# A change to a kernel

A Trainium2 kernel in raw Bass. Each change is traced through the code before it is run; then its result is given, and at the end why.

## The inputs

From the reference program:

~~~python
D_MODEL = 1024
BATCH = 1
SEQ = 256
DEPTH = 2
GRID_W = 64
CTX_LEN = 256
N_HEADS = 8
N_KV_HEADS = 2
HEAD_DIM = 64
GROUP = N_HEADS // N_KV_HEADS
WINDOW = 128
BLOCK = 128
ROPE_BASE = 10000.0
ROPE_FREQS = HEAD_DIM // 4
CONF_W = 256
CONF_K = 31
SC_W = 256
SC_K = 3
FN_W = 256
FN_GROUPS = 4
FN_GROUP_W = FN_W // FN_GROUPS
N_BRANCH = 4
Q_W = N_HEADS * HEAD_DIM
KV_W = N_KV_HEADS * HEAD_DIM
IN_SIZES = (Q_W, KV_W, KV_W, 2 * CONF_W, SC_W, SC_W, SC_W, FN_W, N_BRANCH * D_MODEL)
IN_W = Q_W + 2 * KV_W + 2 * CONF_W + 3 * SC_W + FN_W + N_BRANCH * D_MODEL
D_FF = 2816
FFN_K = 3
EPS = 1e-6
NEG_INF = -1e30
kernel_name = "hybrid_parallel_mixer_dit_block"
_drawn_inputs = setup_inputs
def setup_inputs(seed: int = 0) -> dict:
    key = jax.random.key(seed)
    ks = jax.random.split(key, 25)
    D = D_MODEL
    def nrm(k, shape, s):
        return jax.random.normal(k, shape, jnp.float32) * s
    return {
        "x": nrm(ks[0], (BATCH, SEQ, D), 1.0),
        "c": nrm(ks[1], (BATCH, D), 1.0),
        "ctx": nrm(ks[2], (BATCH, CTX_LEN, D), 1.0),
        "c_ctx": nrm(ks[3], (D,), 1.0),
        "w_ada": nrm(ks[4], (DEPTH, D, 6 * D), 0.5 * D ** -0.5),
        "b_ada": nrm(ks[5], (DEPTH, 6 * D), 0.02),
        "g_mix": 1.0 + nrm(ks[6], (DEPTH, D), 0.02),
        "w_in": nrm(ks[7], (DEPTH, D, IN_W), D ** -0.5),
        "attn_sink": nrm(ks[8], (DEPTH, N_HEADS), 1.0),
        "conf_dw_w": nrm(ks[9], (DEPTH, CONF_K, CONF_W), CONF_K ** -0.5),
        "conf_dw_b": nrm(ks[10], (DEPTH, CONF_W), 0.02),
        "conf_ln_g": 1.0 + nrm(ks[11], (DEPTH, CONF_W), 0.02),
        "conf_ln_b": nrm(ks[12], (DEPTH, CONF_W), 0.02),
        "sc_w": nrm(ks[13], (DEPTH, SC_K, SC_W), SC_K ** -0.5),
        "w_br_attn": nrm(ks[14], (DEPTH, Q_W, D), Q_W ** -0.5),
        "w_br_conf": nrm(ks[15], (DEPTH, CONF_W, D), CONF_W ** -0.5),
        "w_br_sconv": nrm(ks[16], (DEPTH, SC_W, D), SC_W ** -0.5),
        "w_br_fourier": nrm(ks[17], (DEPTH, FN_W, D), FN_W ** -0.5),
        "w_out": nrm(ks[18], (DEPTH, D, D), D ** -0.5),
        "g_ffn": 1.0 + nrm(ks[19], (DEPTH, D), 0.02),
        "w_up": nrm(ks[20], (DEPTH, D, 2 * D_FF), D ** -0.5),
        "ffn_dw_w": nrm(ks[21], (DEPTH, FFN_K, D_FF), FFN_K ** -0.5),
        "ffn_dw_b": nrm(ks[22], (DEPTH, D_FF), 0.02),
        "w_down": nrm(ks[23], (DEPTH, D_FF, D), D_FF ** -0.5),
        "g_final": 1.0 + nrm(ks[24], (D,), 0.02),
    }
def setup_inputs(seed=0):
    import zlib
    import numpy as np
    out = dict(_drawn_inputs(seed))
    spreads = {}
    factors = {'ctx': 3.307,
     'g_mix': 4.827,
     'attn_sink': 8.0,
     'conf_dw_b': 64.0,
     'conf_ln_g': 200.0,
     'conf_ln_b': 200.0,
     'g_ffn': 20.199,
     'ffn_dw_b': 29.533,
     'g_final': 23.077}
    for name, (base, spread) in spreads.items():
        noise = np.random.default_rng([zlib.crc32(name.encode()), seed]).standard_normal(out[name].shape)
        drawn = base * np.exp(spread * noise) if base else spread * noise
        out[name] = __import__('jax').numpy.asarray(drawn.astype(out[name].dtype))
    for name, factor in factors.items():
        out[name] = (out[name] * factor).astype(out[name].dtype)
    return out
~~~

## The kernel

This version passes the check below. Parts that the changes do not touch are left out, as marked.

~~~python
from contextlib import ExitStack
import concourse.bass as bass
from concourse import mybir
F32 = mybir.dt.float32
F32R = mybir.dt.float32r
BF16 = mybir.dt.bfloat16
ALU = mybir.AluOpType
ACT = mybir.ActivationFunctionType
AX = mybir.AxisListType
P = 128
D = 1024
DEPTH = 2
SEQ = 256
CTX = 256
KD = D // P
N_HEADS = 8
HEAD = 64
Q_W, KV_W = 512, 128
# ... lines 19 to 24 left out
NT = SEQ + CTX
PAD = (CONF_K - 1) // 2
SLOTS = 4
# ... lines 28 to 35 left out
for _name, _count, _tiles in PHASES:
    START[_name] = len(SIZE)
    LEN[_name] = _count
    SIZE += [_tiles] * _count
PER_LAYER = len(SIZE)
# ... lines 41 to 45 left out
FIRST_SLOTS = 6
FIRST_LEAD = AHEAD + 1
FIRST_LAG = [0, 0, 1, 2]
LAST_LATE, LAST_LAG = ("dn0", "dn1"), 3
POS = {_g: _p for _p, _g in enumerate(ORDER)}
REDUCE = {START["in"] + 16 if _g == 2 else ADA_START[_g] + 10 + (4 <= _g < 8) + (_g == 5): _g for _g in ADA_START}
# ... lines 52 to 58 stand in the diff
    if _n - AHEAD in ADA_AT:
        FILLS.append(("ada", ADA_AT[_n - AHEAD]))
PLACE = {_f: _p for _p, _f in enumerate(FILLS)}
def ada_vectors(a):
    return 2 if a < ADA_L or a % ADA_L < 16 else 1
# ... lines 64 to 70 left out
for _name, _n in [("cc", 2 * KD), ("b_ada", DEPTH * ADA_L), ("g_mix", DEPTH * KD), ("g_ffn", DEPTH * KD),
                  ("g_final", KD), ("sink", DEPTH * N_HEADS), ("conf_w", DEPTH * TAPS), ("conf_b", DEPTH * 2),
                  ("ln_g", DEPTH * 2), ("ln_b", DEPTH * 2), ("sc_w", DEPTH * 2 * SC_K),
                  ("ffn_w", DEPTH * 2 * HALF_FF * 3), ("ffn_b", DEPTH * 2 * HALF_FF), ("eps", 1), ("one", 1)]:
    VEC[_name] = _at
# ... lines 76 to 82 stand in the diff
NMAT = _at
SQUARED = {1: 0, 2: 8, 3: 16, 4: 23}
SUMMED = {1: 0, 2: 7, 3: 14, 4: 20}
MEAN_IN, SPREAD_IN = 5, 10
def normed(r, s):
    return (2 * r if r < 4 else 7) + s + 1
class Step:
    def __init__(self, n, idx, i=None):
        self.n, self.idx, self.i = n, idx, i
# ... lines 92 to 98 left out
def walk(eng, layer, name, step, lead=0, skip=0, keep=0):
# ... lines 100 to 105 left out
    for idx in range(lead, min(skip * SLOTS, count)):
# ... lines 107 to 112 left out
    for idx in range(max(lead, groups * SLOTS), count):
        step(Step(first + idx, idx))
def program(nc, io):
    ctx = ExitStack()
    with ctx:
# ... lines 118 to 134 left out
        X = place("X", [KD, NT])
# ... lines 136 to 146 left out
        k_all = place("k", [NT])
        v = place("v", [NT // P, KV_W])
# ... lines 149 to 154 left out
        sqa = place("sqa", [NT])
        mat = place("mat", [NMAT])
# ... lines 157 to 161 left out
        nsink = place("nsink", [DEPTH * N_HEADS])
# ... lines 163 to 173 left out
        hid_lo = at("hid_lo", [HALF_FF, NT], F32R, y_off + 4 * HALF_FF * NT)
        x_in = at("x_in", [KD, NT], F32, q_off)
        ada_first = at("ada_first", [FIRST_SLOTS, KD, 2 * P], F32, y_off)
        assert y_off + 4 * FIRST_SLOTS * KD * 2 * P <= q_off + 4 * 5 * NT
        pc = at("pc", [2, NT], F32, y_off + 4 * 16 * NT)
# ... lines 179 to 184 stand in the diff
        assert 4 * NT * 4 <= 4 * 2 * KD * P
        x_g = at("x_g", [KD, SEQ], F32, h_off)
        y_out = at("y_out", [2, D], F32, h_off + 4 * KD * NT)
        psA = [ctx.enter_context(nc.psum_tensor(f"psA{b}", [P, 512], F32)) for b in range(4)]
        psB = [ctx.enter_context(nc.psum_tensor(f"psB{b}", [P, 512], F32)) for b in range(4)]
        def reduce_bank(n):
            if n < START["fn"]:
                return psB[0]
            return psB[n % 2 + (2 if START["cf"] <= n < START["out"] else 0)]
        spread_bank = [psB[3], psB[0]]
        out_bank = psB[2]
        last_bank = [psB[2], psB[1]]
        row_bank = [psB[1], psB[2], psB[3], psA[0]]
        def gate_bank(layer, n):
            return psA[2 * layer + n % 2]
        def mix_bank(layer, n):
            return psB[1] if layer and n % 2 else psB[3]
        def turn_bank(layer, half):
            return psB[0 if layer else half]
# ... lines 204 to 207 left out
        def sem(name):
            return ctx.enter_context(nc.semaphore(name))
        raw_full = [sem(f"raw_full{s}") for s in range(SLOTS)]
        first_in = [sem(f"first_in{c}") for c in range(KD)]
        first_mm, first_row, first_turn, first_mod, wide_zero = map(sem, (
            "first_mm", "first_row", "first_turn", "first_mod", "wide_zero"))
        first_sq, first_sum = sem("first_sq"), sem("first_sum")
        mats_late = sem("mats_late")
        x_full = [sem(f"x_full{j}") for j in range(4)]
        mats_in, vecs_in, x_again, stored = map(sem, ("mats_in", "vecs_in", "x_again", "stored"))
        band_in, band_done, gated = map(sem, ("band_in", "band_done", "gated"))
        head_done, rest_done = sem("head_done"), sem("rest_done")
        chunk_done = sem("chunk_done")
        evac = sem("evac")
        ada_acc, reduced = sem("ada_acc"), sem("ada_reduced")
        folded, v_mm, v_done, spread, sq_last, half_done, x_half = map(sem, (
            "folded", "v_mm", "v_done", "spread", "sq_last", "half_done", "x_half"))
        tap_pool = sem("tap_pool")
# ... lines 226 to 233 stand in the diff
        tap, ln_mean, ln_xc, ln_sq, ln_var, ln_root, ln_inv, ln_n, ln_silu, ln_head, ln_rest = map(sem, (
            "tap", "ln_mean", "ln_xc", "ln_sq", "ln_var", "ln_root", "ln_inv", "ln_n", "ln_silu", "ln_head",
            "ln_rest"))
        m_sum, m_head, m_rest = map(sem, ("m_sum", "m_head", "m_rest"))
        cv, silu, hid_head, hid_rest, fin = map(sem, ("cv", "silu", "hid_head", "hid_rest", "fin"))
        fin_act, x_scaled, x_scaled_last, rows = map(sem, ("fin_act", "x_scaled", "x_scaled_last", "rows"))
        def M(name, n=128, off=0):
            return mat[:, MAT[name] + off:MAT[name] + off + n]
# ... lines 242 to 245 left out
        def streams(layer):
            return 2 if layer == 0 else 1
# ... lines 248 to 261 left out
        def batches(layer):
            return [(s, qi, t) for qi in range(2) for t in range(4) for s in range(streams(layer))]
# ... lines 264 to 280 left out
        def _(sp):
            sp.dma_start(vec[:, :], io["vec"]).then_inc(vecs_in, 16)
            def slot_free(p, shift=0):
                if p >= SLOTS:
                    item, m = FILLS[p - SLOTS]
                    if item == "w":
                        sp.wait_ge(rest_done, m + 1 + shift)
                    else:
                        sp.wait_ge(ada_acc, ADA_STEPS[m])
            def load_ada(a):
                p = PLACE[("ada", a)]
                slot_free(p)
# ... lines 293 to 299 stand in the diff
                if c >= FIRST_SLOTS:
# ... lines 301 to 307 stand in the diff
                    src = io[f"w_{name}{layer}"]
                    def load(st):
                        if st.n < FIRST_LEAD:
                            return
                        p = PLACE[("w", st.n)]
                        slot_free(p, 0 if st.i is None else SLOTS * st.i)
                        dst = raw[:, p % SLOTS, 0:tiles * P]
                        if st.i is None:
                            sp.dma_start(dst, src[st.idx]).then_inc(raw_full[p % SLOTS], 16)
                            if st.n - AHEAD in ADA_AT:
                                load_ada(ADA_AT[st.n - AHEAD])
                        else:
                            sp.dma_start(dst, src[bass.ds(st.up(st.idx), 1)].rearrange("a p n -> p (a n)"))\
                                .then_inc(raw_full[p % SLOTS], 16)
                    walk(sp, layer, name, load, skip=LEN[name] if layer == 0 or name == "in" else 0)
                    if layer == 0 and name == "cf":
                        sp.wait_ge(chunk_done, START["fn"] + 1)
                        sp.wait_ge(tap, CONF_K)
                        sp.wait_ge(tap_pool, POOL_STEPS)
                        sp.wait_ge(o_mm, NB[0])
                        sp.wait_ge(evac, START["at"] + LEN["at"])
                        sp.dma_start(x_in[:, :, :], io["x"]).then_inc(x_again, 16)
            for piece in range(4):
                side, t = divmod(piece, 2)
                sp.wait_ge((fin, fin_act)[t], side + 1)
                sp.dma_start(io["out"][t, :, 512 * side:512 * side + 512], y_out[:, t, 512 * side:512 * side + 512])\
                    .then_inc(stored, 16)
            sp.wait_ge(stored, 16 * 4)
        @block.gpsimd
        def _(pool):
            pool.memset(csil_wide[:, :, :], 0.0).then_inc(wide_zero, 1)
            pool.memset(glu[:, :, :, :], 0.0).then_inc(pads, 1)
            pool.wait_ge(first_mm, KD)
            pool.memset(cx[:, :, :, :], 0.0).then_inc(pads, 1)
            for layer in range(DEPTH):
                if layer:
                    pool.wait_ge(chunk_done, PER_LAYER)
                    pool.memset(cx[:, :, :, :], 0.0).then_inc(pads, 1)
                    pool.memset(glu[:, :, :, :], 0.0).then_inc(pads, 1)
                S = streams(layer)
                T = SEQ * S
                n0 = layer * PER_LAYER
                part = both(sqb[:, 0:T], T)
                s0 = 12 * layer
                pool.wait_ge(evac, n0 + 12)
                for c in range(2):
                    w = 3 * (2 * layer + c)
                    u = both(pc[:, c, 0:T], T)
                    for step in range(6):
# ... lines 357 to 359 left out
                        if step == 5:
                            op = pool.tensor_tensor(u, u, both(pb(layer, c), T), ALU.mult)
                        elif step in (0, 1, 3):
                            op = pool.tensor_scalar(part if step else u, cx[:, c, 0:S, tap3:tap3 + SEQ],
                                                    V("sc_w", w + tap3), 0.0, ALU.mult, ALU.add)
                        else:
                            op = pool.tensor_tensor(u, u, part, ALU.add)
                        op.then_inc(sc_step, 1)
                dst = both(acc[:, 1, 0:T], T)
                c0 = POOL_STEPS * layer
                pool.wait_ge(sc_step, s0 + 12)
                pool.wait_ge(evac, n0 + LEN["in"])
                for j in range(CONF_K):
                    w = V("conf_w", TAPS * layer + CONF_K + j)
                    src = glu[:, 1, 0:S, j:j + SEQ]
                    if j == 0:
                        pool.tensor_scalar(dst, src, w, V("conf_b", 2 * layer + 1), ALU.mult, ALU.add)\
# ... lines 377 to 379 left out
                    pool.tensor_scalar(part, src, w, 0.0, ALU.mult, ALU.add).then_inc(tap_pool, 1)
                    pool.wait_ge(tap_pool, c0 + 2 * j + 1)
                    pool.tensor_tensor(dst, dst, part, ALU.add).then_inc(tap_pool, 1)
                def add(n, idx, o, src):
                    pool.wait_ge(evac, n + idx + 1)
                    dst = branch_sum(layer, o)
                    pool.tensor_tensor(dst, dst, src[:, 0:T], ALU.add).then_inc(m_sum, 1)
# ... lines 387 to 393 left out
                for f in range(2):
                    p0 = HALF_FF * (2 * layer + f)
                    def hidden_rest(st):
                        if st.idx % 2:
                            pair, b = st.idx // 2, (st.idx // 2) % 2
                            pool.wait_ge(hid_head, st.up(p0 + pair + 1, 2))
                            dst = hid_lo[:, bass.ds(st.up(pair, 2), 1), 0:T].rearrange("p a t -> p (a t)")
                            src = hid_hi[:, bass.ds(st.up(pair, 2), 1), 0:T].rearrange("p a t -> p (a t)")
# ... lines 402 to 409 left out
        def _(pe):
# ... lines 411 to 513 left out
            def mean_square(r, s):
                if s:
                    pe.wait_ge(root, normed(r, 0))
                for last, squares in enumerate((sqa, sqb)):
# ... lines 518 to 521 left out
                    for b in range(2 * s, 2 * s + 2):
                        mm = pe.matmul(psB[0][:, b:b + 1], squares[:, b * P:(b + 1) * P], M("mean")[:, 0:1],
                                       start=(not last and b == 2 * s), stop=bool(last), skip_group_check=True)
                mm.then_inc(stat, 1)
            def spread_inverse(r, s):
                pe.wait_ge(inv, normed(r, s))
                for b in range(2 * s, 2 * s + 2):
                    mm = pe.matmul(spread_bank[s][:, b * P:(b + 1) * P], root_col[:, b:b + 1].to_broadcast([P, P]),
                                   M("ident"), start=True, stop=True)
# ... lines 531 to 534 left out
            pe.wait_ge(mats_in, 16)
            pe.wait_ge(first_sum, KD - 1)
            for b in range(4):
                mm = pe.matmul(psB[0][:, b:b + 1], sqa[:, b * P:(b + 1) * P], M("mean")[:, 0:1], start=True, stop=True)
            mm.then_inc(stat, 2)
            pe.wait_ge(inv, 2)
            for b in range(4):
                mm = pe.matmul(spread_bank[b // 2][:, b * P:(b + 1) * P], root_col[:, b:b + 1].to_broadcast([P, P]),
                               M("ident"), start=True, stop=True)
# ... lines 544 to 560 left out
                            mm.then_inc(chunk_done, 1)
                    if j == 0 and at_ + 1 < KD:
                        turn_first(at_ + 1)
            for layer in range(DEPTH):
                n0 = layer * PER_LAYER
# ... lines 566 to 572 stand in the diff
                            mm = pe.matmul(psB[tb][:, c * 256:(c + 1) * 256], f_in(layer, c)[:, tb * P:(tb + 1) * P],
                                           M("chan", 256), start=True, stop=True)
                        mm.then_inc(fc_mm, 1)
                def fourier_positions():
                    pe.wait_ge(fc, fc0 + T // P)
                    for s in range(streams(layer)):
                        for c in range(2):
                            out = psB[2 * s + c][:, 0:SEQ]
                            for h in range(2):
                                mid = f_mid(layer, 2 * s + h)
                                for part in range(2):
                                    mm = pe.matmul(out, mid[:, c, part * P:(part + 1) * P],
                                                   M("pos", SEQ, 512 * h + 256 * part),
                                                   start=(h == 0 and part == 0), stop=(h == 1 and part == 1))
                            mm.then_inc(fn_mm, 1)
                if layer:
                    lead(layer, "in", T, KD, h_hi, h_lo, (h_rest, 32 * layer), 2 * layer)
                for idx in range(AHEAD if layer else FIRST_LEAD, LEN["in"]):
                    st = Step(n0 + idx, idx)
                    reduce_in_front(st)
                    begin(st)
                    both_streams = idx in (12, 13)
                    if both_streams:
                        pe.wait_ge(h_rest, 32 * layer + 16)
# ... lines 597 to 614 stand in the diff
                        fourier_positions()
                    if idx == 15:
                        pe.wait_ge(evac, n0 + 14)
                        for b in range(NT // P):
                            mm = pe.transpose(psB[2][:, b * P:(b + 1) * P], tmp[1][:, b * P:(b + 1) * P], M("ident"))
                        mm.then_inc(v_mm, 1)
                un, b0 = batches(layer), B0[layer]
                def scores(k):
# ... lines 623 to 625 left out
                    if k == 0:
                        pe.wait_ge(rope, 15 * (layer + 1))
                        pe.wait_ge(v_done, layer + 1)
                        pe.wait_ge(evac, n0 + 16)
# ... lines 630 to 632 left out
                    for half in range(2):
                        rows = slice(64 * half, 64 * half + 64)
                        mm = pe.matmul(score_bank(layer, half)[:, 0:nk * P], q[rows, t, q0:q0 + P],
                                       k_all[rows, k0 * P:(k0 + nk) * P], start=True, stop=True)
# ... lines 637 to 642 left out
                def turn(k, half):
# ... lines 644 to 648 left out
                    for b in range(wide(layer, k) // P):
                        mm = pe.transpose(turn_bank(layer, half)[:, b * P:(b + 1) * P],
                                          prob2[:, half, b * P:(b + 1) * P], M("ident"))
# ... lines 652 to 673 left out
                def merge(st, hi, lo, tiles, place, mix, wait):
# ... lines 675 to 682 left out
                    for c in range(tiles):
                        mm = product(mix[:, 0:T], st, KD + c, hi[:, c, 0:T], lo[:, c, 0:T],
                                     c == 0, c == tiles - 1)
                    mm.then_inc(chunk_done, 1)
                for idx in range(LEN["fn"]):
                    st = Step(n0 + START["fn"] + idx, idx)
                    pe.wait_ge(sigd, 34 * layer + 2 + max(idx - 1, 0))
                    pe.wait_ge(evac, n0 + LEN["in"] - (2 if idx == 0 else 0))
                    merge(st, y_hi[:, 0:2, :], y_lo[:, 0:2, :], 2, idx, mix_bank(layer, st.n),
                          [(fn_rest, fc0 + 2 * streams(layer)), (evac, st.n - layer)])
# ... lines 693 to 801 left out
            def turn_rows(kk, t):
# ... lines 803 to 806 left out
                mm = pe.transpose(row_bank[2 * (kk // 4) + t][:, (kk % 4) * P:(kk % 4 + 1) * P],
                                  x_g[:, kk, t * P:(t + 1) * P], M("ident"))
# ... lines 809 to 812 left out
            final_mean(sqa, False)
# ... lines 814 to 823 left out
        def _(act):
            def head(st, tiles):
# ... lines 826 to 832 left out
                act.activation(w_hi[:, s, 0:tiles * P], raw[:, r, 0:tiles * P], ACT.Copy).then_inc(head_done, 1)
# ... lines 834 to 837 left out
            def square(count, o, T, direct, before):
# ... lines 839 to 842 left out
                src = X[:, o, 0:T] if isinstance(o, int) else X[:, bass.ds(o, 1), 0:T].rearrange("p a t -> p (a t)")
                act.activation((sqa if direct else sqb)[:, 0:T], src, ACT.Square).then_inc(sq_done, 1)
# ... lines 845 to 855 left out
            def norm_root(r, s):
                act.wait_ge(stat, normed(r, s))
                act.activation(root_col[:, 2 * s:2 * s + 2], psB[0][:, 2 * s:2 * s + 2], ACT.Sqrt,
# ... lines 859 to 876 left out
                        if norm_streams(r) > 1 and s == 0 and kk == 5:
                            norm_root(r, 1)
                        shifted_head(layer, which, s, kk)
            def shifted_head(layer, which, s, kk):
                cols = slice(s * SEQ, (s + 1) * SEQ)
# ... lines 882 to 887 stand in the diff
            act.wait_ge(wide_zero, 1)
            act.activation(csil_wide[:, :, 0:2], vec[:, VEC["cc"]:VEC["cc"] + 2 * KD].rearrange("p (k c) -> p k c", c=2),
                           ACT.Silu).then_inc(csil_done, 1)
            square_buf = [sqa, tmp[0], tmp[1], sqb]
            for kk in range(KD):
# ... lines 893 to 900 left out
            act.activation(root_col[:, :], psB[0][:, 0:4], ACT.Sqrt, bias=V("eps", 0)).then_inc(root, 2)
            for ahead in range(2):
                head(Step(ahead - AHEAD, 0), 8)
            for c in range(KD):
# ... lines 905 to 909 left out
                act.activation(ada_sum[:, c % 2, 0:2 * P], psB[1][:, 0:2 * P], ACT.Copy).then_inc(first_row, 1)
                for s in range(2):
                    cols = slice(s * SEQ, (s + 1) * SEQ)
                    act.wait_ge(ht, 2 * c + s + 1)
                    act.activation(h_hi[:, c, cols], tmp[c % 2][:, cols], ACT.Identity,
                                   bias=mod[:, 0, c, s:s + 1]).then_inc(h_head, 1)
            for layer in range(DEPTH):
                n0 = layer * PER_LAYER
                T = SEQ * streams(layer)
                if layer:
                    norm(layer, 0)
                for idx in range(LEN["in"]):
                    st = Step(n0 + idx, idx)
                    if st.n:
# ... lines 924 to 929 stand in the diff
                        act.wait_ge(band_in, 16)
                        act.activation(band[:, 2, :], M("ident"), ACT.Copy).then_inc(band_done, 1)
                        act.activation(band[:, 0:2, :], acc[:, 0, 0:2 * P].rearrange("p (m n) -> p m n", m=2), ACT.Copy)\
                            .then_inc(band_done, 1)
                    if idx == 11:
                        for tb in range(T // P):
                            act.wait_ge(fc_mm, fc0 + tb + 1)
                            act.activation(f_mid(layer, tb), psB[tb][:, :].rearrange("p (c n) -> p c n", c=2),
                                           ACT.Copy).then_inc(fc, 1)
                    if idx == 13:
                        for j in range(2 * streams(layer)):
                            s, c = divmod(j, 2)
                            act.wait_ge(fn_mm, fc0 + j + 1)
                            act.activation(y_hi[:, c, s * SEQ:(s + 1) * SEQ], psB[j][:, 0:SEQ], ACT.Copy)\
                                .then_inc(fn_head, 1)
                    if idx in (14, 16):
                        act.wait_ge(chunk_done, st.n + 1)
                        act.activation(sig[(idx - 14) // 2][:, 0:T], psA[st.slot][:, 0:T], ACT.Sigmoid)\
# ... lines 948 to 951 left out
                def weigh(k, half):
# ... lines 953 to 956 left out
                    act.activation(prob2[:, half, 0:wide(layer, k)], score_bank(layer, half)[:, 0:wide(layer, k)],
                                   ACT.Exp, bias=small[:, b % 2, 1, half:half + 1], scale=HEAD ** -0.5,
# ... lines 959 to 993 left out
                def gate(name, b, place=None):
                    def step(st):
# ... lines 996 to 1002 left out
                        sg = (sig if b == 3 else gsig)[st.n % 2]
# ... lines 1004 to 1021 left out
                for idx in range(LEN["at"]):
# ... lines 1023 to 1030 left out
                    if idx == 7:
                        act.wait_ge(ln_var, layer + 1)
                        act.activation(sqb[:, 0:T], psB[0][:, 0:T], ACT.Sqrt, bias=V("eps", 0),
                                       scale=float(D // CONF_W)).then_inc(ln_root, 1)
# ... lines 1035 to 1069 left out
                for f in range(2):
                    p0 = HALF_FF * (2 * layer + f)
                    def hidden_head(n, pair, b):
                        act.wait_ge(evac, n)
                        dst = hid_hi[:, bass.ds(pair, 1), 0:T].rearrange("p a t -> p (a t)")
                        act.activation(dst, sig[b][:, 0:T], ACT.Copy).then_inc(hid_head, 1)
                    def lift(st):
# ... lines 1077 to 1086 left out
                        else:
                            act.wait_ge(evac, st.up(st.n))
                            act.activation(tmp[b][:, 0:T], tmp[b][:, 0:T], ACT.Silu).then_inc(silu, 1)
# ... lines 1090 to 1096 left out
            act.wait_ge(inv, normed(2 * DEPTH, 0))
            for side in range(2):
                act.wait_ge(rows, 2 * side + 2)
# ... lines 1100 to 1102 left out
        def _(dve):
            def rest(st, tiles):
# ... lines 1105 to 1109 left out
                dve.tensor_tensor(w_lo[:, s, 0:tiles * P], raw[:, r, 0:tiles * P],
                                  w_hi[:, s, 0:tiles * P].bitcast(F32), ALU.subtract).then_inc(rest_done, 1)
            def size(st, name):
                return SIZE[START[name]] if st.i is not None else SIZE[(st.n + AHEAD) % PER_LAYER]
            def ada_step(a):
# ... lines 1115 to 1122 left out
                for vv in range(ada_vectors(a)):
                    w, dst, c = raw[:, p % SLOTS, 0:KD * P], ada_sum[:, vv, :], csil[:, kk, vv:vv + 1]
# ... lines 1125 to 1165 left out
            def add_square(count, T):
                r, o = divmod(count, 8)
                if 0 < o < 7:
# ... lines 1169 to 1171 left out
                    dve.tensor_tensor(sqa[:, 0:T], sqa[:, 0:T], sqb[:, 0:T], ALU.add).then_inc(sq_sum, 1)
            def add_stream_square(r, s):
# ... lines 1174 to 1176 left out
                dve.tensor_tensor(sqa[:, cols], sqa[:, cols], sqb[:, cols], ALU.add).then_inc(sq_sum, 1)
# ... lines 1178 to 1196 left out
            def inverse_root(r, s):
                dve.wait_ge(root, normed(r, s))
                dve.reciprocal(root_col[:, 2 * s:2 * s + 2], root_col[:, 2 * s:2 * s + 2]).then_inc(inv, 1)
# ... lines 1200 to 1221 left out
            def scaled(layer, which, s, kk):
# ... lines 1223 to 1225 left out
                dve.scalar_tensor_tensor(tmp[kk % 2][:, cols], X[:, kk, cols], gsc[:, which, s, kk:kk + 1],
                                         spread_bank[s][:, cols], ALU.mult, ALU.mult).then_inc(ht, 1)
            def shifted_rest(layer, which, s, kk):
                r, cols = 2 * layer + which, slice(s * SEQ, (s + 1) * SEQ)
                dve.wait_ge(h_head, 16 * r + KD * s + kk + 1)
                dve.scalar_tensor_tensor(h_lo[:, kk, cols], tmp[kk % 2][:, cols], mod[:, layer, 24 * which + kk, s:s + 1],
                                         h_hi[:, kk, cols].bitcast(F32), ALU.add, ALU.subtract).then_inc(h_rest, 1)
# ... lines 1233 to 1238 left out
            for kk in range(1, KD):
# ... lines 1240 to 1242 left out
                dve.tensor_tensor(sqa[:, 0:NT], sqa[:, 0:NT], square_buf[1 + (kk - 1) % 3][:, 0:NT], ALU.add)\
                    .then_inc(first_sum, 1)
            dve.wait_ge(root, 2)
            dve.reciprocal(root_col[:, :], root_col[:, :]).then_inc(inv, 2)
# ... lines 1247 to 1249 left out
            for c in range(KD):
                dve.wait_ge(first_turn, c + 1)
                dve.tensor_scalar(mod[:, 0, c, :], psB[2][:, 0:2], V("b_ada", c), None, ALU.add)
                dve.tensor_scalar(gsc[:, 0, :, c], psB[2][:, 2:4], first_bias[:, c:c + 1], V("g_mix", c),
                                  ALU.add, ALU.mult).then_inc(first_mod, 1)
# ... lines 1255 to 1257 left out
                for s in range(2):
                    cols = slice(s * SEQ, (s + 1) * SEQ)
                    dve.scalar_tensor_tensor(tmp[c % 2][:, cols], X[:, c, cols], gsc[:, 0, s, c:c + 1],
                                             spread_bank[s][:, cols], ALU.mult, ALU.mult).then_inc(ht, 1)
                for s in range(2):
                    cols = slice(s * SEQ, (s + 1) * SEQ)
                    dve.wait_ge(h_head, 2 * c + s + 1)
                    dve.scalar_tensor_tensor(h_lo[:, c, cols], tmp[c % 2][:, cols], mod[:, 0, c, s:s + 1],
                                             h_hi[:, c, cols].bitcast(F32), ALU.add, ALU.subtract).then_inc(h_rest, 1)
                if c < 2:
                    rest(Step(c + 2 - AHEAD, 0), 8)
            for layer in range(DEPTH):
                n0 = layer * PER_LAYER
                S = streams(layer)
# ... lines 1272 to 1274 left out
                dve.wait_ge(pads, 2 * (layer + 1))
                for idx in range(LEN["in"]):
                    st = Step(n0 + idx, idx)
# ... lines 1278 to 1284 left out
                    if idx == 13:
                        for j in range(2 * S):
                            s, c = divmod(j, 2)
                            dve.wait_ge(fn_head, 4 * layer + j + 1)
                            dve.tensor_tensor(y_lo[:, c, s * SEQ:(s + 1) * SEQ], psB[j][:, 0:SEQ],
                                              y_hi[:, c, s * SEQ:(s + 1) * SEQ].bitcast(F32), ALU.subtract)\
                                .then_inc(fn_rest, 1)
# ... lines 1292 to 1299 left out
                    elif idx in (7, 9):
                        c = (idx - 7) // 2
                        dve.wait_ge(evac, st.n)
                        dve.tensor_tensor(cx[:, c, 0:S, 1:1 + SEQ], both(ps[:, 0:T], T), both(pc[:, c, 0:T], T),
                                          ALU.mult).then_inc(evac, 1)
                    elif idx in (10, 11):
                        dve.tensor_copy(pb(layer, idx - 10), ps[:, 0:T]).then_inc(evac, 1)
                    elif idx == 12:
                        dve.tensor_copy(k_all[:, :], ps[:, :]).then_inc(evac, 1)
                    elif idx == 13:
                        dve.tensor_copy(tmp[1][:, :], ps[:, :]).then_inc(evac, 1)
                    elif idx in (15, 17):
                        c = (idx - 15) // 2
                        dve.wait_ge(sigd, 34 * layer + c + 1)
                        dve.tensor_tensor(glu[:, c, 0:S, PAD:PAD + SEQ], both(ps[:, 0:T], T),
                                          both(sig[c][:, 0:T], T), ALU.mult).then_inc(evac, 2)
                    if layer and idx < KD:
                        shifted_rest(layer, 0, 1, idx)
# ... lines 1318 to 1335 stand in the diff
                    w = V("conf_w", TAPS * layer + j)
                    src, dst = glu[:, 0, 0:S, j:j + SEQ], both(acc[:, 0, 0:T], T)
                    if j == 0:
                        dve.wait_ge(evac, n0 + LEN["in"])
                        op = dve.tensor_scalar(dst, src, w, V("conf_b", 2 * layer), ALU.mult, ALU.add)
                    else:
                        dve.wait_ge(tap, CONF_K * layer + j)
                        op = dve.scalar_tensor_tensor(dst, src, w, dst, ALU.mult, ALU.add)
                    op.then_inc(tap, 1)
                un, b0 = batches(layer), B0[layer]
                def peak(k):
# ... lines 1347 to 1349 left out
                    sink = nsink[:, layer * N_HEADS + t:layer * N_HEADS + t + 5:4]
# ... lines 1351 to 1355 left out
                    dve.scalar_tensor_tensor(sm[:, 1, :], sm[:, 0, :], -HEAD ** -0.5, sink, ALU.mult, ALU.min)\
# ... lines 1357 to 1359 left out
                def weight_sum(k):
# ... lines 1361 to 1363 left out
                    dve.tensor_tensor(sm[:, 4, :], sm[:, 2, :], sm[:, 3, :], ALU.add).then_inc(den, 1)
# ... lines 1365 to 1372 left out
                def branch(name, b, place=None):
                    def step(st):
# ... lines 1375 to 1397 left out
                        sg = (sig if b == 3 else gsig)[st.n % 2][:, 0:T]
                        ps = (psB[st.n % 2] if b == 3 else mix_bank(layer, st.n))[:, 0:T]
                        if b == 0:
                            t = branch_sum(layer, o)
                        else:
                            t = (tmp if b == 3 else gtmp)[st.n % 2][:, 0:T]
# ... lines 1404 to 1406 left out
                        dve.scalar_tensor_tensor(t, sg, 1.0, ps, ALU.add, ALU.mult).then_inc(evac, 1)
# ... lines 1408 to 1415 left out
                def merged_rest(o):
                    dve.wait_ge(m_head, 8 * layer + o + 1)
                    dve.scalar_tensor_tensor(mg_lo[:, o, 0:T], branch_sum(layer, o), 0.5,
                                             mg_hi[:, o, 0:T].bitcast(F32), ALU.mult, ALU.subtract).then_inc(m_rest, 1)
# ... lines 1420 to 1424 left out
                for idx in range(LEN["at"]):
# ... lines 1426 to 1456 left out
                    if idx == 4:
                        dve.wait_ge(ln_mean, layer + 1)
                        for c in range(2):
                            dve.scalar_tensor_tensor(acc[:, c, 0:T], psB[2][:, 0:T], -float(D // CONF_W),
                                                     acc[:, c, 0:T], ALU.mult, ALU.add).then_inc(ln_xc, 1)
# ... lines 1462 to 1468 left out
                def residual(name, which, r, ada_col):
                    def step(st):
# ... lines 1471 to 1475 left out
                        for s in range(S):
# ... lines 1477 to 1479 left out
                            if st.i is None:
                                dst, src = X[:, st.idx, cols], old[:, st.idx, cols]
                                g = mod[:, layer, ada_col + st.idx, s:s + 1]
                            else:
                                dst = X[:, bass.ds(o, 1), cols].rearrange("p a t -> p (a t)")
                                src = dst
                                g = mod[:, layer, bass.ds(o + ada_col, 1), s:s + 1].rearrange("p a b -> p (a b)")
                            op = dve.scalar_tensor_tensor(dst, bank[:, cols], g, src, ALU.mult, ALU.add)
# ... lines 1488 to 1493 left out
                def all_residuals(name, r, ada_col):
                    sts = [Step(n0 + START[name] + idx, idx) for idx in range(LEN[name])]
# ... lines 1496 to 1501 left out
                for f in range(2):
                    p0 = HALF_FF * (2 * layer + f)
                    def lift(st):
# ... lines 1505 to 1508 left out
                        if st.idx % 2 == 0:
                            w = 3 * p0 + 3 * pair
                            c0 = 2 * p0 + 2 * pair
                            t3, p3 = both(tmp[b][:, 0:T], T), both(ps, T)
                            dve.wait_ge(cv, st.up(c0 + 1, 4))
                            dve.scalar_tensor_tensor(t3[:, :, 1:SEQ], p3[:, :, 0:SEQ - 1], Vd("ffn_w", st.up(w, 6)),
                                                     t3[:, :, 1:SEQ], ALU.mult, ALU.add).then_inc(cv, 1)
                            dve.wait_ge(cv, st.up(c0 + 2, 4))
                            dve.scalar_tensor_tensor(t3[:, :, 0:SEQ - 1], p3[:, :, 1:SEQ],
                                                     Vd("ffn_w", st.up(w + 2, 6)), t3[:, :, 0:SEQ - 1],
                                                     ALU.mult, ALU.add).then_inc(evac, 1)
                        else:
# ... lines 1521 to 1523 left out
                            dve.tensor_tensor(sig[b][:, 0:T], ps, tmp[b][:, 0:T], ALU.mult).then_inc(evac, 1)
# ... lines 1525 to 1533 left out
            dve.tensor_scalar(x_g[:, KD - 1, :], X[:, KD - 1, 0:SEQ], V("g_final", KD - 1), None, ALU.mult)\
                .then_inc(x_scaled_last, 1)
            inverse_root(2 * DEPTH, 0)
            dve.wait_ge(inv, normed(2 * DEPTH, 0))
            for side in range(2):
                dve.wait_ge(rows, 2 * side + 1)
                dve.tensor_scalar(y_out[:, 0, 512 * side:512 * side + 512], row_bank[2 * side][:, :],
                                  root_col[:, 0:1], None, ALU.mult).then_inc(fin, 1)
def constants():
    import numpy as np
    m = np.zeros((P, NMAT), np.float64)
    def put(name, a, off=0):
        m[:a.shape[0], MAT[name] + off:MAT[name] + off + a.shape[1]] = a
# ... lines 1547 to 1559 stand in the diff
    put("chan", np.kron(np.eye(2), np.sin(ang)), 128)
    n = np.arange(SEQ)
    ang = 2 * np.pi * (np.outer(n, n) % SEQ) / SEQ
    scale = 1.0 / np.sqrt(SEQ * 64)
    for h in range(2):
        put("pos", np.cos(ang)[h * P:(h + 1) * P] * scale, 512 * h)
        put("pos", -np.sin(ang)[h * P:(h + 1) * P] * scale, 512 * h + 256)
    m = m.astype(np.float32)
    inv = np.float32(10000.0) ** (-np.arange(16, dtype=np.float32) / np.float32(16))
    pos = np.stack([n // 64, n % 64]).astype(np.float32)
# ... lines 1570 to 1578 stand in the diff
    import concourse.bacc as bacc
    from concourse.bass_utils import run_bass_kernel_spmd as run
    a = {name: np.asarray(x) for name, x in inputs.items()}
    def tiles(w):
        kk, mm = w.shape
        return w.reshape(kk // P, P, mm // P, P).transpose(2, 0, 1, 3)
    def chunks(t):
        n, c = t.shape[:2]
        return np.ascontiguousarray(t.transpose(0, 2, 1, 3).reshape(n, P, c * P))
    def channels(x):
        return x.T.reshape(-1, P, x.shape[0]).transpose(1, 0, 2)
    arrays = {"mat": constants()}
    i = np.arange(P)
    arrays["band"] = np.concatenate([np.where(i[None, :] <= i[:, None], 0.0, -1e30),
                                     np.where(i[None, :] >= i[:, None], 0.0, -1e30)], axis=1).astype(np.float32)
    heads = np.concatenate([np.arange(HEAD) + HEAD * h for t in range(4) for h in (t, t + 4)])
    arrays["x"] = np.ascontiguousarray(np.concatenate([channels(a["x"][0]), channels(a["ctx"][0])], axis=2))
    vec = np.zeros((P, NVEC), np.float32)
    def put(name, cols, off=0):
        vec[:, VEC[name] + off:VEC[name] + off + cols.shape[1]] = cols
    put("cc", np.stack([a["c"][0].reshape(KD, P), a["c_ctx"].reshape(KD, P)], 2).transpose(1, 0, 2).reshape(P, -1))
    put("b_ada", a["b_ada"].reshape(-1, P).T)
    put("g_mix", a["g_mix"].reshape(-1, P).T)
    put("g_ffn", a["g_ffn"].reshape(-1, P).T)
    put("g_final", a["g_final"].reshape(-1, P).T)
    put("sink", np.broadcast_to(a["attn_sink"].reshape(1, -1), (P, DEPTH * N_HEADS)))
    put("conf_w", a["conf_dw_w"].reshape(DEPTH, CONF_K, 2, P).transpose(3, 0, 2, 1).reshape(P, -1))
    put("conf_b", a["conf_dw_b"].reshape(-1, P).T)
    put("ln_g", a["conf_ln_g"].reshape(-1, P).T)
    put("ln_b", a["conf_ln_b"].reshape(-1, P).T)
    put("sc_w", a["sc_w"].reshape(DEPTH, SC_K, 2, P).transpose(3, 0, 2, 1).reshape(P, -1))
    put("ffn_w", a["ffn_dw_w"].reshape(DEPTH, 3, 2 * HALF_FF, P).transpose(3, 0, 2, 1).reshape(P, -1))
    put("ffn_b", a["ffn_dw_b"].reshape(-1, P).T)
# ... lines 1612 to 1614 left out
    arrays["w_ada"] = np.ascontiguousarray(a["w_ada"].reshape(DEPTH, KD, P, 6, D).transpose(0, 3, 1, 2, 4)
                                           .reshape(-1, P, D))
    arrays["w_first"] = np.ascontiguousarray(a["w_ada"][0].reshape(KD, P, 6, KD, P)[:, :, 0:2]
                                             .transpose(3, 1, 0, 2, 4).reshape(KD, P, -1))
    for layer in range(DEPTH):
# ... lines 1620 to 1626 stand in the diff
        br = [tiles(a["w_br_attn"][layer][heads]), tiles(a["w_br_conf"][layer]), tiles(a["w_br_sconv"][layer]),
              tiles(a["w_br_fourier"][layer])]
        for name, b in (("fn", 3), ("sc", 2), ("cf", 1)):
            arrays[f"w_{name}{layer}"] = chunks(np.concatenate([gates[b], br[b]], axis=1))
        at_chunks = [gates[0][2 * g + part] if part < 2 else np.concatenate([br[0][2 * g], br[0][2 * g + 1]])
                     for g, part in AT_ORDER]
        arrays[f"w_at{layer}"] = chunks(np.stack(at_chunks))
        arrays[f"w_out{layer}"] = chunks(tiles(a["w_out"][layer]))
        up = tiles(a["w_up"][layer]).reshape(2, 2, HALF_FF, KD, P, P)
        down = tiles(a["w_down"][layer])
        for f in range(2):
            arrays[f"w_up{f}{layer}"] = chunks(up[:, f].transpose(1, 0, 2, 3, 4).reshape(2 * HALF_FF, KD, P, P))
            arrays[f"w_dn{f}{layer}"] = chunks(down[:, f * HALF_FF:(f + 1) * HALF_FF])
    nc = bacc.Bacc("TRN2", target_bir_lowering=False, num_devices=1)
    io = {name: nc.dram_tensor(name, x.shape, F32, kind="ExternalInput").ap() for name, x in arrays.items()}
    io["out"] = nc.dram_tensor("out", (SEQ // P, P, D), F32, kind="ExternalOutput").ap()
    program(nc, io)
    r = run(nc, [arrays], core_ids=[0])
    return np.ascontiguousarray(r.results[0]["out"].reshape(1, SEQ, D))
~~~

## The check

Each version is built for the chip and then run in the instruction-level simulator with its race detector on. The run must end, and the outputs must be finite and agree with the reference within bounds. A version can fail by a data race, a semaphore race, a deadlock, NaN or inf, wrong values, a read of memory that it has not written, or a refusal by the build. The simulator fills memory that was never written with NaN and refuses most reads of bytes that still belong to an earlier tile.

## Change 1, to the kernel above

~~~diff
--- before.py
+++ after.py
@@ -52,7 +52,8 @@
 ADA_END = {ADA_START[_g] + 8: _g for _g in ADA_START}
 ADA_AT = {ADA_START[_g] + _k: 8 * _g + _k for _g in ADA_START for _k in range(8)}
 assert len(ADA_AT) == DEPTH * ADA_L - ADA_A and max(REDUCE) < PER_LAYER - 1
-ROT_AT = {5: 0, 6: 1, 7: 2, 8: 3, 14: 4}
+ROPE_AT = {5: 0, 6: 1, 7: 2, 8: 3, 14: 4}
+SWAP_AT = {2: 0, 3: 1, 4: 2, 5: 3, 13: 4}
 FILLS = []
 for _n in range(TOTAL):
     FILLS.append(("w", _n))
@@ -76,7 +77,7 @@
     _at += _n
 NVEC = _at
 MAT, _at = {}, 0
-for _name, _n in [("ident", 128), ("mean", 128), ("fold", 32), ("rot", 128), ("chan", 256), ("pos", 1024),
+for _name, _n in [("ident", 128), ("mean", 128), ("fold", 32), ("chan", 256), ("pos", 1024),
                   ("cos", 256), ("sin", 256)]:
     MAT[_name] = _at
     _at += _n
@@ -179,6 +180,7 @@
         cx = at("cx", [2, 2, SEQ + 2], F32, y_off + 4 * 18 * NT)
         tmp = [at(f"tmp{b}", [NT], F32, t_off + 4 * NT * b) for b in range(2)]
         sig = [at(f"sig{b}", [NT], F32, t_off + 4 * NT * (2 + b)) for b in range(2)]
+        swap = [sig[j // 2][:, SEQ * (j % 2):SEQ * (j % 2 + 1)] for j in range(4)] + [sqa[:, 0:SEQ]]
         qsig = [q[:, b, :] for b in range(2)]
         gtmp = [at(f"gtmp{b}", [NT], F32, sum_off + 4 * NT * b) for b in range(2)]
         gsig = [at(f"gsig{b}", [NT], F32, sum_off + 4 * NT * (2 + b)) for b in range(2)]
@@ -226,8 +228,8 @@
         csil_done, nsink_done, mod_done, gsc_done = map(sem, ("csil_done", "nsink_done", "mod_done", "gsc_done"))
         sq_done, sq_sum, stat, root, inv, ht, h_head, h_rest = map(sem, (
             "sq_done", "sq_sum", "stat", "root", "inv", "ht", "h_head", "h_rest"))
-        pads, rot, rope, fc_mm, fc, fn_mm, fn_head, fn_rest = map(sem, (
-            "pads", "rot", "rope", "fc_mm", "fc", "fn_mm", "fn_head", "fn_rest"))
+        pads, swapped, rope, fc_mm, fc, fn_mm, fn_head, fn_rest = map(sem, (
+            "pads", "swapped", "rope", "fc_mm", "fc", "fn_mm", "fn_head", "fn_rest"))
         sc_step, sc_head, sc_rest, sigd = map(sem, ("sc_step", "sc_head", "sc_rest", "sigd"))
         s_mm, negm, expd, den, pn, t_mm, pt, o_mm, o_head, o_rest = map(sem, (
             "s_mm", "negm", "expd", "den", "pn", "t_mm", "pt", "o_mm", "o_head", "o_rest"))
@@ -293,7 +295,7 @@
                 sp.dma_start(raw[:, p % SLOTS, 0:KD * P], io["w_ada"][a]).then_inc(raw_full[p % SLOTS], 16)
             for j in range(4):
                 sp.dma_start(X[:, 2 * j:2 * j + 2, :], io["x"][:, 2 * j:2 * j + 2, :]).then_inc(x_full[j], 16)
-            sp.dma_start(mat[:, 0:MAT["rot"]], io["mat"][:, 0:MAT["rot"]]).then_inc(mats_in, 16)
+            sp.dma_start(mat[:, 0:MAT["chan"]], io["mat"][:, 0:MAT["chan"]]).then_inc(mats_in, 16)
             for c in range(KD):
                 for n in ([0, 1], [2], [3])[c] if c < 3 else []:
                     sp.dma_start(raw[:, n, 0:KD * P], io["w_in0"][n]).then_inc(raw_full[n], 16)
@@ -301,7 +303,7 @@
                     sp.wait_ge(first_mm, c - FIRST_SLOTS + 1)
                 sp.dma_start(ada_first[:, c % FIRST_SLOTS, :, :].rearrange("p k n -> p (k n)"), io["w_first"][c])\
                     .then_inc(first_in[c], 16)
-            sp.dma_start(mat[:, MAT["rot"]:NMAT], io["mat"][:, MAT["rot"]:NMAT]).then_inc(mats_late, 16)
+            sp.dma_start(mat[:, MAT["chan"]:NMAT], io["mat"][:, MAT["chan"]:NMAT]).then_inc(mats_late, 16)
             sp.dma_start(acc[:, 0, 0:2 * P], io["band"]).then_inc(band_in, 16)
             for layer in range(DEPTH):
                 for name, _, tiles in PHASES:
@@ -566,7 +568,8 @@
                 T = SEQ * streams(layer)
                 fc0 = 4 * layer
                 def fourier_channels():
-                    pe.wait_ge(rope, 15 * layer + 12)
+                    if layer == 0:
+                        pe.wait_ge(mats_late, 16)
                     pe.wait_ge(evac, n0 + 6)
                     for tb in range(T // P):
                         for c in range(2):
@@ -597,18 +600,6 @@
                     cols = NT if both_streams else T
                     from_h(st, cols, psA[st.slot][:, 0:cols]).then_inc(chunk_done, 1)
                     reduction_read(st, 1)
-                    if idx in ROT_AT:
-                        j = ROT_AT[idx]
-                        if layer == 0 and j == 0:
-                            pe.wait_ge(mats_late, 16)
-                        pe.wait_ge(evac, n0 + (j if j < 4 else 12) + 1)
-                        if j >= 2:
-                            pe.wait_ge(rope, 15 * layer + 3 * (j - 2) + 1)
-                        if j == 4:
-                            pe.wait_ge(fn_rest, fc0 + 2 * streams(layer))
-                        src = q[:, j, 0:SEQ] if j < 4 else k_all[:, 0:SEQ]
-                        pe.matmul(psB[1 + 2 * (j % 2)][:, 0:SEQ], M("rot"), src, start=True, stop=True)\
-                            .then_inc(rot, 1)
                     if idx == 10:
                         fourier_channels()
                     if idx == 12:
@@ -882,6 +873,12 @@
                 act.wait_ge(ht, 16 * (2 * layer + which) + KD * s + kk + 1)
                 act.activation(h_hi[:, kk, cols], tmp[kk % 2][:, cols], ACT.Identity,
                                bias=mod[:, layer, 24 * which + kk, s:s + 1]).then_inc(h_head, 1)
+            def swap_halves(n0, j):
+                act.wait_ge(evac, n0 + (j if j < 4 else 12) + 1)
+                src = q[:, j, 0:SEQ] if j < 4 else k_all[:, 0:SEQ]
+                for quarter in range(4):
+                    act.dma_start(swap[j][32 * quarter:32 * quarter + 32, :],
+                                  src[32 * (quarter ^ 1):32 * (quarter ^ 1) + 32, :]).then_inc(swapped, 16)
             act.wait_ge(vecs_in, 16)
             act.activation(csil[:, :, :].rearrange("p k c -> p (k c)"), vec[:, VEC["cc"]:VEC["cc"] + 2 * KD],
                            ACT.Silu)
@@ -924,6 +921,8 @@
                         head(st, size(st, layer, "in"))
                     if layer and idx < KD:
                         shifted_head(layer, 0, 1, idx)
+                    if idx in SWAP_AT:
+                        swap_halves(n0, SWAP_AT[idx])
                     fc0 = 4 * layer
                     if layer == 0 and idx == 8:
                         act.wait_ge(mats_late, 16)
@@ -1318,18 +1317,17 @@
                     if idx == 16:
                         dve.wait_ge(v_mm, layer + 1)
                         dve.tensor_copy(v[:, :, :].rearrange("p b n -> p (b n)"), psB[2][:, :]).then_inc(v_done, 1)
-                    if idx in ROT_AT:
-                        j = ROT_AT[idx]
+                    if idx in ROPE_AT:
+                        j = ROPE_AT[idx]
                         dst = q[:, j, 0:SEQ] if j < 4 else k_all[:, 0:SEQ]
                         r = 15 * layer + 3 * j
-                        dve.wait_ge(rot, 5 * layer + j + 1)
-                        if j >= 2:
-                            dve.wait_ge(rope, r - 3)
-                        dve.tensor_tensor(tmp[j % 2][:, 0:SEQ], psB[1 + 2 * (j % 2)][:, 0:SEQ], M("sin", SEQ),
-                                          ALU.mult).then_inc(rope, 1)
+                        if layer == 0 and j == 0:
+                            dve.wait_ge(mats_late, 16)
+                        dve.wait_ge(swapped, 64 * (5 * layer + j + 1))
+                        dve.tensor_tensor(swap[j], swap[j], M("sin", SEQ), ALU.mult).then_inc(rope, 1)
                         dve.tensor_tensor(dst, dst, M("cos", SEQ), ALU.mult).then_inc(rope, 1)
                         dve.wait_ge(rope, r + 2)
-                        dve.tensor_tensor(dst, dst, tmp[j % 2][:, 0:SEQ], ALU.add).then_inc(rope, 1)
+                        dve.tensor_tensor(dst, dst, swap[j], ALU.add).then_inc(rope, 1)
                     if layer == 0:
                         ada_behind(st)
                 def conv_tap(j):
@@ -1547,13 +1545,6 @@
     put("ident", np.eye(P))
     put("mean", np.full((P, P), 1.0 / D))
     put("fold", np.tile(np.eye(32), (4, 1)))
-    r = np.zeros((P, P))
-    for g in range(P // 32):
-        for j in range(16):
-            a, b = 32 * g + j, 32 * g + 16 + j
-            r[b, a] = -1.0
-            r[a, b] = 1.0
-    put("rot", r)
     c = np.arange(64)
     ang = 2 * np.pi * np.outer(c, c) / 64
     put("chan", np.kron(np.eye(2), np.cos(ang)))
@@ -1570,9 +1561,10 @@
     a = np.zeros((64, SEQ), np.float32)
     for axis in range(2):
         for half in range(2):
-            a[axis * 32 + half * 16:axis * 32 + half * 16 + 16] = pos[axis][None, :] * inv[:, None]
+            a[half * 32 + axis * 16:half * 32 + axis * 16 + 16] = pos[axis][None, :] * inv[:, None]
     m[:, MAT["cos"]:MAT["cos"] + SEQ] = np.tile(np.cos(a), (2, 1))
-    m[:, MAT["sin"]:MAT["sin"] + SEQ] = np.tile(np.sin(a), (2, 1))
+    side = np.where(np.arange(P) % 64 < 32, -1.0, 1.0)[:, None].astype(np.float32)
+    m[:, MAT["sin"]:MAT["sin"] + SEQ] = np.tile(np.sin(a), (2, 1)) * side
     return m
 def kernel(**inputs):
     import numpy as np
@@ -1620,7 +1612,8 @@
         w = a["w_in"][layer]
         at = np.cumsum([0, Q_W, KV_W, KV_W, 2 * CONF_W, SC_W, SC_W, SC_W, FN_W])
         wq, wk, wv, wcf, wb, wc, wx, wf = (tiles(w[:, s:e]) for s, e in zip(at[:-1], at[1:]))
-        wq = tiles(w[:, heads])
+        wq = tiles(w[:, heads].reshape(D, N_HEADS, 2, 2, HEAD // 4).swapaxes(2, 3).reshape(D, -1))
+        wk = tiles(w[:, Q_W:Q_W + KV_W].reshape(D, KV_W // HEAD, 2, 2, HEAD // 4).swapaxes(2, 3).reshape(D, -1))
         gates = tiles(w[:, at[-1]:]).reshape(4, KD, KD, P, P)
         arrays[f"w_in{layer}"] = chunks(np.concatenate(
             [wq, wf, wc[0:1], wx[0:1], wc[1:2], wx[1:2], wb, wk, wv, wcf[2:3], wcf[0:1], wcf[3:4], wcf[1:2]]))
~~~

### Trace

1. Hunks in order.
- `ROT_AT` becomes `ROPE_AT` (same indices), and `SWAP_AT = {2: 0, 3: 1, 4: 2, 5: 3, 13: 4}` is new.
- The `rot` matrix leaves `MAT`, so NMAT shrinks by 128.
- `swap` names four half buffers in `sig[0]`, `sig[1]` and a fifth in `sqa[:, 0:SEQ]`.
- Semaphore `rot` becomes `swapped`.
- The `mat` load is split at `chan` instead of `rot`.
- `fourier_channels` loses `rope >= 15*layer+12` and gains `mats_late >= 16` in layer 0.
- The PE rotation matmuls into psB[1] and psB[3] go, with their waits on evac, rope and fn_rest.
- ScalarE gains `swap_halves`, four DMAs per j, each adding 16 to `swapped`, called after the head and shifted head.
- VectorE waits `swapped >= 64*(5*layer+j+1)` and works on `swap[j]`.
- The constants reorder the angles and sign the sine; the wq and wk columns are permuted.

2. Constants. Do the angles, sign and swap agree? Each head's 64 columns, viewed as (axis 2, half 2, 16), become (half, axis, 16). The angle rows go to `half*32 + axis*16`, the same order. The old matrix had r[b,a] = -1 and r[a,b] = 1, so out[a] = -src[b] and out[b] = src[a]. The new partner is 32 rows away, fetched by `quarter ^ 1`: rows 0-31 take 32-63, and rows 64-95 take 96-127. `side` is -1 for rows with `% 64 < 32`, which is the minus for a. Both q and k of both streams are permuted alike, so a score keeps its sum; v is untouched. The arithmetic is sound.

3. Matrix load. Does anything read `chan`, `cos` or `sin` before they land? VectorE waits `mats_late >= 16` before j = 0 in layer 0, and PE waits on it in `fourier_channels`. The early part, 0 to `MAT["chan"]`, still holds ident, mean and fold. That closes.

4. Legality of the DMAs. They go from SBUF to SBUF, F32 to the F32 views of sig and sqa, 32 partitions by 256 columns, partitions taken from dim 0. No cast or transpose appears. The source `q` and destination shapes are both [32, 256]. Bound check: `swap[3]` is `sig[1][:, 256:512]`, inside NT = 512.

5. Source readiness. `act.wait_ge(evac, n0 + j + 1)` for j < 4, and `n0 + 13` for j = 4: VectorE wrote k_all at idx 12 with evac n0+13. At idx 2 the wait is n0+1, at idx 5 it is n0+4, each for a chunk at least two earlier. ScalarE at idx 13 needs only VectorE's idx 12, which depends on chunk 12 and on nothing ScalarE does later in idx 13. No cycle shows in the printed lines.

6. Reuse of sig. ScalarE overwrites `sig[0]` with a sigmoid at idx 14 after chunk_done n0+15. Has VectorE finished `swap[0]` and `swap[1]`, at idx 5 and 6? Chunk 14 reuses the psA slot of chunk 10 (four slots), evacuated by VectorE after idx 8's rope lines in program order. `sig[1]` at idx 16 likewise follows chunk 12's evacuation. The slot waits themselves are in left-out lines, but the passing code needs them for the same banks.

7. Reuse of sqa at idx 13. In layer 0 its early readers feed stat and inv, whose results precede the h chunks. In layer 1 `norm_root(r, 1)` on ScalarE waits on stat before any swap, so PE has read sqa. The next write of it by the later norm comes after the scores, which wait `rope >= 15*(layer+1)`. No hole shows.

8. PSUM after the removed waits. Layer 0 `fourier_channels` writes psB[0..3] after evac n0+6. The spread banks psB[3] and psB[0] were read by VectorE in the prologue, earlier on its queue, so this closes. In layer 1, T//P = 2 and the writes go to psB[0] and psB[1]. psB[0] is `spread_bank[1]`, read by `scaled(1, 0, 1, kk)` around idx < 8. The old wait put VectorE at idx 8; the new one gives only idx 5 directly, and chunk 10's slot gives idx 6. The place of those `scaled` calls (lines 1278 to 1284) and the weight waits of `begin` are left out. This stays a possible exposure, not a finding.

9. fn_rest. The j = 4 rotation waited for it, since it used psB[1]. The v transpose uses psB[2] after evac n0+14, which VectorE posts after its idx 13 fn_rest work. That closes.

10. Counting `swapped` in layer 0. ScalarE issues j = 0 at idx 2: four DMAs, total 64. At idx 3 it issues j = 1, total 128, having waited only for evac 2. At idx 4, 192; at idx 5, 256. No ScalarE line waits on `swapped`. VectorE first waits at its idx 5, `swapped >= 64`. Is j = 0 sure to have landed when 64 is seen? The j = 1 DMAs need only evac 2, posted by VectorE at idx 1, long before its idx 5 wait. Up to 16 DMAs can therefore be in flight on this one semaphore.

11. Does one queue order them? The Trainium skill, in DMA: Bandwidth & Descriptors, states that completion is not FIFO per issuing engine, and that two in-flight DMAs sharing a semaphore let the later one's engine completions fill the earlier one's count; it asks for one semaphore per in-flight slot. Here three j = 0 DMAs (48) plus 16 from j = 1 meet `>= 64` with a quarter of `swap[0]` missing. VectorE would then multiply unlanded rows, and overwrite `q[:, 0, 0:SEQ]` by cos while a DMA still reads it.

12. Further trips. j = 1 waits for 128 with j = 2 and j = 3 possibly in flight; j = 2 waits for 192 with j = 3 in flight. At j = 3 the value 256 is the whole total, since j = 4 needs evac 13, after VectorE's idx 8 wait. j = 4 waits for 320, the whole total. In layer 1, j = 0 waits for 384 with totals up to 576 reachable. The ambiguous waits are j = 0, 1, 2 of each layer. The other input loads avoid this shape: `raw_full`, `x_full` and `first_in` each hold one semaphore per in-flight buffer, and `stored` is awaited only at its full total.

13. Weighing. The shared `swapped` count is the earliest fault, at VectorE's idx 5 of layer 0, and follows from the program text on any timing: different increments can meet the wait. The data hazard on `swap[0]` and q follows from it. The layer 1 psB[0] exposure comes later and rests on unseen lines. The values are right if the waits happen to hold. The expected report is a semaphore race on `swapped`; a checker that takes one queue's DMAs as ordered would leave room for a pass.

Verdict before the run: it fails with a semaphore race (chance of passing: 14 in 100).

### Result

The version failed with a semaphore race.

~~~text
SemaphoreRace: DVE (I-11448) waits for semaphore $158 swapped >= 64, which can be met by Activation (I-9205) (incremented it to 16), Activation (I-9206) (incremented it to 32), Activation (I-9207) (incremented it to 48), Activation (I-9208) (incremented it to 64) and also by Activation (I-9223) (incremented it to 176), Activation (I-9224) (incremented it to 192), Activation (I-9229) (incremented it to 208), Activation (I-9230) (incremented it to 224): on hardware the wait may pass after either.
~~~

## Trying a fix

Steps 10 to 12 found it. The wait `swapped >= 64` is VectorE's for j = 0; totals 16 to 64 are that swap's DMAs, 176 and 192 come from j = 2, 208 and 224 from j = 3. Each j needs its own semaphore, counted at full totals.

~~~diff
--- before.py
+++ after.py
@@ -229,6 +229,7 @@
         sq_done, sq_sum, stat, root, inv, ht, h_head, h_rest = map(sem, (
             "sq_done", "sq_sum", "stat", "root", "inv", "ht", "h_head", "h_rest"))
-        pads, swapped, rope, fc_mm, fc, fn_mm, fn_head, fn_rest = map(sem, (
-            "pads", "swapped", "rope", "fc_mm", "fc", "fn_mm", "fn_head", "fn_rest"))
+        pads, rope, fc_mm, fc, fn_mm, fn_head, fn_rest = map(sem, (
+            "pads", "rope", "fc_mm", "fc", "fn_mm", "fn_head", "fn_rest"))
+        swapped = [sem(f"swapped{j}") for j in range(5)]
         sc_step, sc_head, sc_rest, sigd = map(sem, ("sc_step", "sc_head", "sc_rest", "sigd"))
         s_mm, negm, expd, den, pn, t_mm, pt, o_mm, o_head, o_rest = map(sem, (
@@ -879,5 +880,5 @@
                 for quarter in range(4):
                     act.dma_start(swap[j][32 * quarter:32 * quarter + 32, :],
-                                  src[32 * (quarter ^ 1):32 * (quarter ^ 1) + 32, :]).then_inc(swapped, 16)
+                                  src[32 * (quarter ^ 1):32 * (quarter ^ 1) + 32, :]).then_inc(swapped[j], 16)
             act.wait_ge(vecs_in, 16)
             act.activation(csil[:, :, :].rearrange("p k c -> p (k c)"), vec[:, VEC["cc"]:VEC["cc"] + 2 * KD],
@@ -1324,5 +1325,5 @@
                         if layer == 0 and j == 0:
                             dve.wait_ge(mats_late, 16)
-                        dve.wait_ge(swapped, 64 * (5 * layer + j + 1))
+                        dve.wait_ge(swapped[j], 64 * (layer + 1))
                         dve.tensor_tensor(swap[j], swap[j], M("sin", SEQ), ALU.mult).then_inc(rope, 1)
                         dve.tensor_tensor(dst, dst, M("cos", SEQ), ALU.mult).then_inc(rope, 1)
~~~

Each semaphore receives four increments of 16 per layer, so 64 and then 128 are full totals. Layer 1's increments follow `evac` counts that VectorE posts after its layer 0 waits. The patch takes four more semaphores, which likely fit. The main risk is a fault that the first one hid: layer 1's `psB[0]` after the removed `rope` wait, or a use of `sqa` or `sig` in left-out lines. Chance of passing: 80 in 100.

The patched version failed with a data race.

~~~text
PsumBankConflict: PSUM bank conflict (core 0): PE WRITE(psB0) and the earlier DVE READ(psB0) both use PSUM bank 4, partitions 0-31, and nothing orders them: the earlier instruction is DVE instruction #792 and engine PE is only synchronized with DVE instructions through #791. Two engines may not access one 2048-byte PSUM bank within the same 32-partition quadrant at the same time, reads included and whether or not their bytes overlap (here partitions 0-127 on DVE and 0-127 on PE): the bank is one single-ported RAM per partition and the hardware does not arbitrate. On trn2 the NEFF runs to completion and NRT reports TRAINIUM_NC_ERROR_TYPE_PSUM_COLLISION (NRT_EXEC_COMPLETED_WITH_ERR, code 1004), a colliding read can return corrupted data and a colliding Activation or DVE write is mostly dropped; measured for every pairing of a PE write, an Activation read or write and a DVE read or write in one block, clean across quadrants and across banks. Order the two with a semaphore wait, or put them on different banks. (neuron-cc's scheduler fences such pairs, in a pass concourse does not run; Ti
~~~

### A second try, on top of the first

The message names no `swapped` wait: the first fault is gone and one it hid shows, the exposure left open in step 8. TensorE's write of `psB0` (bank 4) is not ordered after DVE #792, a read; TensorE knows DVE through #791. The message's end is cut. `FIRST_LEAD` is 4, so `AHEAD` is 3: #791 is likely VectorE's `rest` for chunk 10 at idx 7 of layer 1, and #792 the `scaled` for kk = 7, which reads `spread_bank[1]`. Dropping `rope >= 15*layer + 12`, posted at idx 8, left `fourier_channels` with `evac >= n0 + 6`. A repair must cover that read. `scaled` posts `ht`, whose total there is 32 + 8 + 7 + 1 = 48, or `16 * (2 * layer + 1)`. Waiting for it names the last reader and restores no tie to the rotation.

~~~diff
--- before.py
+++ after.py
@@ -572,4 +572,5 @@
                     if layer == 0:
                         pe.wait_ge(mats_late, 16)
+                    pe.wait_ge(ht, 16 * (2 * layer + 1))
                     pe.wait_ge(evac, n0 + 6)
                     for tb in range(T // P):
~~~

In layer 1 the wait for 48 puts the `psB[0]` write after the last stream 1 `scaled`; in layer 0 the total 16 is already posted in the prologue. VectorE needs nothing from chunk 10 for that `scaled`, and the old `rope` wait asked for idx 8, so no deadlock is expected. All `ht` increments come from VectorE in order. What remains is that #792 is placed through left-out lines, and that another removed wait may still matter. Chance of passing: 84 in 100.

The patched version passed the check.

The run confirms that both faults are gone in the check; no chip run was made. The semaphores and the `ht` wait cure them and keep the swap; the cost is that layer 1's `fourier_channels` waits for the last `scaled`. "Each j needs its own semaphore" is too strong: holding back later swaps would also order the counts. Placing #791 and #792, and `AHEAD` as 3, guessed at left-out lines.

## Why change 1 failed

Two rules decide the case. A wait for a count proves that one batch landed only if no other batch's increments can stand in for it. The Trainium skill's DMA page gives the reason: completion is not FIFO per issuing engine, and each in-flight slot needs its own semaphore. Before the change TensorE did the rotation, and its matmuls raised `rot` by 1 each, in order, so no count was ambiguous. By that page a chip could be harmed too: VectorE could multiply rows of `swap[0]` that have not landed, or scale `q` by cos while a DMA still reads it (not run).

The second rule is from the skill's PSUM page: two engines may not access one bank in one quadrant at the same time, so a write needs an order after every earlier read by another engine. The old `rope` wait gave `fourier_channels` that order as a side effect, because VectorE reaches idx 8's rotation only after idx 7. `evac >= n0 + 6` alone proves only idx 5.

The trace in hindsight. The forecast of a semaphore race was right. Steps 10 and 11 decided it: the shared count, then the rule that one queue's DMAs do not complete in order. Step 11's example is wrong in detail. A 32-partition DMA runs on 16 engines and raises the count by one per engine, each after that engine's earlier writes, so all 16 increments of a j = 1 DMA would show that j = 0 has landed. On a chip the count is met early by a mix: engines that run ahead add increments of later swaps while other engines still owe data of j = 0. The message lists increments that, by their totals, come from j = 2 and j = 3.

The result settles step 13's doubt about a checker that orders one queue's DMAs. Step 8's exposure on psB[0] proved real in kind: once the first fault was mended, the check reported a read of that bank that the write did not wait for. That the read is layer 1's last `scaled` rests on left-out lines, though the patched version, which adds only the `ht` wait, passed. Steps 6 and 7 lean on left-out slot waits and norm lines, and no run reported a fault there.

To carry over. When a change sends several DMA batches through one semaphore with a wait per batch, count which later batches can be issued before each wait has passed. If there are any, and nothing holds them back until the increments that the wait counts have arrived, their increments can meet it. When a change drops a wait with the work it served, list what else that wait ordered, PSUM banks included.
